# Earlier start for the first sample page-key loads: key slot placement and the waits ahead of them

A Trainium2 kernel in raw Bass, reviewed for correctness before it was run.

## The reference

~~~python
import jax, jax.numpy as jnp
from jax import lax
import numpy as np
D_MODEL = 2048
BATCH = 1
SEQ = 512
DEPTH = 1
DEC_BATCH = 8
DEC_SEQ = 4
PAST_LEN = 2048
PAGE_SIZE = 128
EPS = 1e-6
D_RNN = D_MODEL // 2
LRU_BLOCKS = 16
LRU_BLOCK_W = D_RNN // LRU_BLOCKS
CONV_W = 4
LRU_C = 8.0
MLA_HEADS = 16
Q_LORA = D_MODEL // 4
KV_LORA = D_MODEL // 8
NOPE_DIM = 128
ROPE_DIM = 64
V_DIM = 128
ROPE_THETA = 10000.0
Q_BLOCK = 128
MEM_TOKENS = 256
MEM_HEADS = 4
MEM_HEAD_DIM = D_MODEL // 8
N_BRANCH = 3
PEER_HEADS = 8
PEER_KEYS = 128
PEER_EXPERTS = PEER_KEYS * PEER_KEYS
PEER_KEY_DIM = 128
PEER_TOPK = 16
PEER_BLOCK = 128
kernel_name = "hybrid_rglru_mla_mem_peer_step"
def rmsnorm(x, g):
    xf = x.astype(jnp.float32)
    y = xf * lax.rsqrt(jnp.mean(xf * xf, axis=-1, keepdims=True) + EPS)
    return (y * g.astype(jnp.float32)).astype(x.dtype)
def rope(x, pos):
    half = ROPE_DIM // 2
    inv = ROPE_THETA ** (-jnp.arange(half, dtype=jnp.float32) / half)
    ang = pos.astype(jnp.float32)[:, None] * inv[None, :]
    ang = ang.reshape((ang.shape[0],) + (1,) * (x.ndim - 3) + (half,))
    cos, sin = jnp.cos(ang).astype(x.dtype), jnp.sin(ang).astype(x.dtype)
    x1, x2 = x[..., :half], x[..., half:]
    return jnp.concatenate([x1 * cos - x2 * sin, x1 * sin + x2 * cos], axis=-1)
def causal_conv(xr, conv0, conv_w, conv_b):
    s = xr.shape[1]
    xcat = jnp.concatenate([conv0.astype(xr.dtype), xr], axis=1)
    out = conv_b + sum(xcat[:, k:k + s] * conv_w[k] for k in range(CONV_W))
    return out, xcat[:, s:]
def rglru(xc, h0, w_rec_a, b_rec_a, w_rec_x, b_rec_x, lru_lambda):
    b, s, _ = xc.shape
    xf = xc.astype(jnp.float32)
    xb = xf.reshape(b, s, LRU_BLOCKS, LRU_BLOCK_W)
    r = jax.nn.sigmoid(jnp.einsum('bsni,nij->bsnj', xb, w_rec_a.astype(jnp.float32)).reshape(b, s, D_RNN) + b_rec_a.astype(jnp.float32))
    i = jax.nn.sigmoid(jnp.einsum('bsni,nij->bsnj', xb, w_rec_x.astype(jnp.float32)).reshape(b, s, D_RNN) + b_rec_x.astype(jnp.float32))
    log_a = -LRU_C * r * jax.nn.softplus(-lru_lambda.astype(jnp.float32))
    a = jnp.exp(log_a)
    u = jnp.sqrt(-jnp.expm1(2.0 * log_a)) * (i * xf)
    def step(h, au):
        a_t, u_t = au
        h = a_t * h + u_t
        return h, h
    h_last, hs = lax.scan(step, h0.astype(jnp.float32), (jnp.swapaxes(a, 0, 1), jnp.swapaxes(u, 0, 1)))
    return jnp.swapaxes(hs, 0, 1).astype(xc.dtype), h_last.astype(xc.dtype)
def mla_attend(q_abs, q_pe, ckv, kpe, q_pos, k_pos):
    scale = (NOPE_DIM + ROPE_DIM) ** -0.5
    def one_block(blk):
        qa, qp, pos = blk
        s = (jnp.einsum('bqhc,bkc->bhqk', qa, ckv).astype(jnp.float32)
             + jnp.einsum('bqhr,bkr->bhqk', qp, kpe).astype(jnp.float32)) * scale
        s = jnp.where(k_pos[None, :] <= pos[:, None], s, -jnp.inf)
        p = jax.nn.softmax(s, axis=-1).astype(ckv.dtype)
        return jnp.einsum('bhqk,bkc->bqhc', p, ckv)
    b, sq = q_abs.shape[:2]
    if sq > Q_BLOCK and sq % Q_BLOCK == 0:
        nb = sq // Q_BLOCK
        def split(t):
            return jnp.moveaxis(t.reshape((b, nb, Q_BLOCK) + t.shape[2:]), 1, 0)
        o = lax.map(one_block, (split(q_abs), split(q_pe), q_pos.reshape(nb, Q_BLOCK)))
        return jnp.moveaxis(o, 0, 1).reshape(q_abs.shape)
    return one_block((q_abs, q_pe, q_pos))
def mem_attend(q, k, v):
    s = jnp.einsum('bshd,bmhd->bhsm', q, k).astype(jnp.float32) * (MEM_HEAD_DIM ** -0.5)
    p = jax.nn.softmax(s, axis=-1).astype(v.dtype)
    return jnp.einsum('bhsm,bmhd->bshd', p, v)
def peer(h, w_peer_query, peer_sub_keys, peer_u, peer_v):
    shp = h.shape
    h2 = h.reshape(-1, D_MODEL)
    t = h2.shape[0]
    nb = -(-t // PEER_BLOCK)
    hp = jnp.pad(h2, ((0, nb * PEER_BLOCK - t), (0, 0))).reshape(nb, PEER_BLOCK, D_MODEL)
    def one_block(hb):
        tb = hb.shape[0]
        q = jnp.einsum('td,dhpk->thpk', hb, w_peer_query)
        s = jnp.einsum('thpk,hpnk->thpn', q, peer_sub_keys).astype(jnp.float32)
        s1, i1 = lax.top_k(s[:, :, 0], PEER_TOPK)
        s2, i2 = lax.top_k(s[:, :, 1], PEER_TOPK)
        cand = (s1[..., :, None] + s2[..., None, :]).reshape(tb, PEER_HEADS, PEER_TOPK * PEER_TOPK)
        cidx = (i1[..., :, None] * PEER_KEYS + i2[..., None, :]).reshape(tb, PEER_HEADS, PEER_TOPK * PEER_TOPK)
        top, sel = lax.top_k(cand, PEER_TOPK)
        idx = jnp.take_along_axis(cidx, sel, axis=-1)
        w = jax.nn.softmax(top, axis=-1)
        act = jax.nn.gelu(jnp.einsum('thkd,td->thk', peer_u[idx], hb).astype(jnp.float32))
        return jnp.einsum('thk,thkd->td', (w * act).astype(hb.dtype), peer_v[idx])
    out = lax.map(one_block, hp)
    return out.reshape(-1, D_MODEL)[:t].reshape(shp)
def hybrid_layer(x, mem_k, mem_v, h0, conv0, ckv_past, krope_past,
                 g_mix, w_in, conv_w, conv_b, w_rec_a, b_rec_a, w_rec_x, b_rec_x, lru_lambda, w_o_lru,
                 g_q_a, w_q_b, g_kv_a, w_kv_b, w_o_mla, w_o_mem, w_out,
                 g_ffn, w_peer_query, peer_sub_keys, peer_u, peer_v, g_final):
    b, s, _ = x.shape
    p_len = ckv_past.shape[1]
    h = rmsnorm(x, g_mix)
    proj = h @ w_in
    offsets = np.cumsum([D_RNN, D_RNN, Q_LORA, KV_LORA + ROPE_DIM, MEM_HEADS * MEM_HEAD_DIM]).tolist()
    xr, gr, qa, kva, qm, gates = jnp.split(proj, offsets, axis=-1)
    xc, conv_last = causal_conv(xr, conv0, conv_w, conv_b)
    y_lru, h_last = rglru(xc, h0, w_rec_a, b_rec_a, w_rec_x, b_rec_x, lru_lambda)
    y_lru = y_lru * jax.nn.gelu(gr)
    q_pos = p_len + jnp.arange(s)
    q = jnp.einsum('bsc,chd->bshd', rmsnorm(qa, g_q_a), w_q_b)
    q_nope, q_pe = q[..., :NOPE_DIM], rope(q[..., NOPE_DIM:], q_pos)
    ckv_new = rmsnorm(kva[..., :KV_LORA], g_kv_a)
    krope_new = rope(kva[..., KV_LORA:], q_pos)
    ckv_all = jnp.concatenate([ckv_past.astype(x.dtype), ckv_new], axis=1)
    krope_all = jnp.concatenate([krope_past.astype(x.dtype), krope_new], axis=1)
    k_pos = jnp.arange(p_len + s)
    q_abs = jnp.einsum('bshn,chn->bshc', q_nope, w_kv_b[..., :NOPE_DIM])
    o_lat = mla_attend(q_abs, q_pe, ckv_all, krope_all, q_pos, k_pos)
    o_mla = jnp.einsum('bshc,chv->bshv', o_lat, w_kv_b[..., NOPE_DIM:]).reshape(b, s, MLA_HEADS * V_DIM)
    o_mem = mem_attend(qm.reshape(b, s, MEM_HEADS, MEM_HEAD_DIM), mem_k, mem_v).reshape(b, s, MEM_HEADS * MEM_HEAD_DIM)
    g_l, g_a, g_m = jnp.split(jax.nn.sigmoid(gates), N_BRANCH, axis=-1)
    merged = g_l * (y_lru @ w_o_lru) + g_a * (o_mla @ w_o_mla) + g_m * (o_mem @ w_o_mem)
    x = x + merged @ w_out
    x = x + peer(rmsnorm(x, g_ffn), w_peer_query, peer_sub_keys, peer_u, peer_v)
    return rmsnorm(x, g_final), ckv_new, krope_new, h_last, conv_last
def setup_inputs(seed: int = 0) -> dict:
    key = jax.random.key(seed)
    ks = jax.random.split(key, 40)
    f32 = jnp.float32
    def nrm(k, shape, scale):
        return jax.random.normal(k, shape, f32) * scale
    def gain(k, d):
        return 1.0 + 0.01 * jax.random.normal(k, (d,), f32)
    n_pages = PAST_LEN // PAGE_SIZE
    n_used = DEC_BATCH * n_pages
    n_pool = n_used + (n_used + 3) // 4
    page_table = jax.random.permutation(ks[0], n_pool)[:n_used].reshape(DEC_BATCH, n_pages).astype(jnp.int32)
    in_width = 2 * D_RNN + Q_LORA + KV_LORA + ROPE_DIM + MEM_HEADS * MEM_HEAD_DIM + N_BRANCH * D_MODEL
    a_c = jax.random.uniform(ks[1], (D_RNN,), f32, minval=0.9, maxval=0.999)
    p_a = a_c ** (1.0 / LRU_C)
    lru_lambda = jnp.log(p_a) - jnp.log1p(-p_a)
    return {
        'x_prompt': nrm(ks[2], (BATCH, SEQ, D_MODEL), 1.0),
        'x_sample': nrm(ks[3], (DEC_BATCH, DEC_SEQ, D_MODEL), 1.0),
        'cache_mla_ckv': nrm(ks[4], (n_pool, PAGE_SIZE, KV_LORA), 1.0),
        'cache_mla_krope': nrm(ks[5], (n_pool, PAGE_SIZE, ROPE_DIM), 1.0),
        'cache_mem_k': nrm(ks[6], (DEC_BATCH, MEM_TOKENS, MEM_HEADS, MEM_HEAD_DIM), 1.0),
        'cache_mem_v': nrm(ks[7], (DEC_BATCH, MEM_TOKENS, MEM_HEADS, MEM_HEAD_DIM), 1.0),
        'state_lru_h': nrm(ks[8], (DEC_BATCH, D_RNN), 0.5),
        'state_lru_conv': nrm(ks[9], (DEC_BATCH, CONV_W - 1, D_RNN), 1.0),
        'page_table': page_table,
        'mem_prompt': nrm(ks[10], (BATCH, MEM_TOKENS, D_MODEL), 1.0),
        'g_mix': gain(ks[11], D_MODEL),
        'w_in': nrm(ks[12], (D_MODEL, in_width), D_MODEL ** -0.5),
        'conv_w': nrm(ks[13], (CONV_W, D_RNN), CONV_W ** -0.5),
        'conv_b': nrm(ks[14], (D_RNN,), 0.01),
        'w_rec_a': nrm(ks[15], (LRU_BLOCKS, LRU_BLOCK_W, LRU_BLOCK_W), LRU_BLOCK_W ** -0.5),
        'b_rec_a': nrm(ks[16], (D_RNN,), 0.01),
        'w_rec_x': nrm(ks[17], (LRU_BLOCKS, LRU_BLOCK_W, LRU_BLOCK_W), LRU_BLOCK_W ** -0.5),
        'b_rec_x': nrm(ks[18], (D_RNN,), 0.01),
        'lru_lambda': lru_lambda,
        'w_o_lru': nrm(ks[19], (D_RNN, D_MODEL), D_RNN ** -0.5),
        'g_q_a': gain(ks[20], Q_LORA),
        'w_q_b': nrm(ks[21], (Q_LORA, MLA_HEADS, NOPE_DIM + ROPE_DIM), Q_LORA ** -0.5),
        'g_kv_a': gain(ks[22], KV_LORA),
        'w_kv_b': nrm(ks[23], (KV_LORA, MLA_HEADS, NOPE_DIM + V_DIM), KV_LORA ** -0.5),
        'w_o_mla': nrm(ks[24], (MLA_HEADS * V_DIM, D_MODEL), (MLA_HEADS * V_DIM) ** -0.5),
        'g_mem': gain(ks[25], D_MODEL),
        'w_mem_k': nrm(ks[26], (D_MODEL, MEM_HEADS, MEM_HEAD_DIM), D_MODEL ** -0.5),
        'w_mem_v': nrm(ks[27], (D_MODEL, MEM_HEADS, MEM_HEAD_DIM), D_MODEL ** -0.5),
        'w_o_mem': nrm(ks[28], (MEM_HEADS * MEM_HEAD_DIM, D_MODEL), (MEM_HEADS * MEM_HEAD_DIM) ** -0.5),
        'w_out': nrm(ks[29], (D_MODEL, D_MODEL), D_MODEL ** -0.5),
        'g_ffn': gain(ks[30], D_MODEL),
        'w_peer_query': nrm(ks[31], (D_MODEL, PEER_HEADS, 2, PEER_KEY_DIM), D_MODEL ** -0.5),
        'peer_sub_keys': nrm(ks[32], (PEER_HEADS, 2, PEER_KEYS, PEER_KEY_DIM), PEER_KEY_DIM ** -0.5),
        'peer_u': nrm(ks[33], (PEER_EXPERTS, D_MODEL), D_MODEL ** -0.5),
        'peer_v': nrm(ks[34], (PEER_EXPERTS, D_MODEL), PEER_HEADS ** -0.5),
        'g_final': gain(ks[35], D_MODEL),
    }
def reference(x_prompt, x_sample, cache_mla_ckv, cache_mla_krope, cache_mem_k, cache_mem_v,
              state_lru_h, state_lru_conv, page_table, mem_prompt,
              g_mix, w_in, conv_w, conv_b, w_rec_a, b_rec_a, w_rec_x, b_rec_x, lru_lambda, w_o_lru,
              g_q_a, w_q_b, g_kv_a, w_kv_b, w_o_mla, g_mem, w_mem_k, w_mem_v, w_o_mem, w_out,
              g_ffn, w_peer_query, peer_sub_keys, peer_u, peer_v, g_final):
    weights = (g_mix, w_in, conv_w, conv_b, w_rec_a, b_rec_a, w_rec_x, b_rec_x, lru_lambda, w_o_lru,
               g_q_a, w_q_b, g_kv_a, w_kv_b, w_o_mla, w_o_mem, w_out,
               g_ffn, w_peer_query, peer_sub_keys, peer_u, peer_v, g_final)
    dt = x_prompt.dtype
    b = x_prompt.shape[0]
    mn = rmsnorm(mem_prompt, g_mem)
    mem_k_prompt = jnp.einsum('bmd,dhk->bmhk', mn, w_mem_k)
    mem_v_prompt = jnp.einsum('bmd,dhk->bmhk', mn, w_mem_v)
    y_prompt, ckv_prompt, krope_prompt, lru_h_prompt, lru_conv_prompt = hybrid_layer(
        x_prompt, mem_k_prompt, mem_v_prompt,
        jnp.zeros((b, D_RNN), dt), jnp.zeros((b, CONV_W - 1, D_RNN), dt),
        jnp.zeros((b, 0, KV_LORA), dt), jnp.zeros((b, 0, ROPE_DIM), dt), *weights)
    db = x_sample.shape[0]
    ckv_past = cache_mla_ckv[page_table].reshape(db, -1, KV_LORA)
    krope_past = cache_mla_krope[page_table].reshape(db, -1, ROPE_DIM)
    y_sample, ckv_sample, krope_sample, lru_h_sample, lru_conv_sample = hybrid_layer(
        x_sample, cache_mem_k, cache_mem_v, state_lru_h, state_lru_conv, ckv_past, krope_past, *weights)
    return (y_prompt, y_sample, ckv_prompt, krope_prompt, mem_k_prompt, mem_v_prompt,
            lru_h_prompt, lru_conv_prompt, ckv_sample, krope_sample, lru_h_sample, lru_conv_sample)
_drawn_inputs = setup_inputs
def setup_inputs(seed=0):
    import zlib
    import numpy as np
    out = dict(_drawn_inputs(seed))
    spreads = {}
    factors = {'g_mix': 4.391,
     'b_rec_a': 41.909,
     'b_rec_x': 30.55,
     'g_q_a': 8.0,
     'g_kv_a': 6.3,
     'g_mem': 15.282,
     'g_ffn': 12.156,
     'g_final': 33.813,
     'conv_b': 4.848}
    for name, (base, spread) in spreads.items():
        noise = np.random.default_rng([zlib.crc32(name.encode()), seed]).standard_normal(out[name].shape)
        drawn = base * np.exp(spread * noise) if base else spread * noise
        out[name] = __import__('jax').numpy.asarray(drawn.astype(out[name].dtype))
    for name, factor in factors.items():
        out[name] = (out[name] * factor).astype(out[name].dtype)
    return out
~~~

## The kernel before

This version passed the check below.

Parts that the change does not touch are left out, as marked.

~~~python
from contextlib import ExitStack
import numpy as np
import concourse.bass as bass
from concourse import mybir
F32 = mybir.dt.float32
U32 = mybir.dt.uint32
I32 = mybir.dt.int32
ALU = mybir.AluOpType
ACT = mybir.ActivationFunctionType
AX = mybir.AxisListType
ds = bass.ds
P = 128
D = 2048
SETUP = 16 * 12
KD = D // P
SEQ = 512
NB = 8
NS = 4
SAMP = NB * NS
T = SEQ + SAMP
HALF = T // 2
NRNN = 8
MLA_H = 16
ROPE = 64
PAGES = 16
PAST = PAGES * P
PAIRED = NB // 2
KSLOTS, VSLOTS = 5, 8
MEM = 256
MEM_H = 4
PH = 8
TOPK = 16
EPS = 1e-6
MLA_SCALE = (128 + 64) ** -0.5
MEM_SCALE = 256 ** -0.5
GELU_A = 0.044715
GELU_S = 0.7978845608028654
SLOT = 2048
NROWS = 4
DENSE = 2
EXPERTS = 128 * 128
TILES = {3: 128, 4: 32, 2: 128, 0: 128, 1: 128}
A_TILES, B_TILES = (3, 4), (0, 1, 2)
A_LO, A_N, B_N = 3 * P, P + SAMP, 3 * P
PAIRS = (3, 4, 2, 0, 1)
JOBS = (("u", 3), ("u", 4), ("v", 3), ("v", 4), ("u", 2), ("v", 2), ("v", 0), ("v", 1))
FINAL = (3, 4, 2, 0, 1)
HELD = 88
AHEAD = 48
CHUNK = 32
NBUF = 5
SIX = 126
WRING = 3
RING = 5
TILE = 2048
GR, QM, QA, CKV, KROPE, XR, NPROJ = 0, 8, 16, 20, 22, 23, 31
HT = 0
PROJ = HT + KD * T
OMLA = PROJ + (NPROJ + 1) * T
RINGAT = OMLA + KD * T
SCR = RINGAT + RING * SLOT
NSCR = 7032
ARENA = SCR + NSCR
MN = OMLA
MEMK = MN + KD * MEM
MEMV = MEMK + 8 * MEM
PROJ_ORDER = [XR + c for c in range(8)] + [GR + c for c in range(8)] + [QA, QA + 1, QA + 2, QA + 3, CKV, CKV + 1, KROPE] + [QM + c for c in range(8)]
def proj_pair(n):
    return n % 3 if n < 16 else (n + 1) % 2
class Count:
    def __init__(self, sem):
        self.sem, self.base, self.k, self.i, self.per = sem, 0, 0, None, 0
    def value(self):
        n = self.base + self.k
        return n if self.i is None else self.i * self.per + n
    def up(self, eng, ins):
        self.k += 1
        ins.then_inc(self.sem, 1)
        eng.wait_ge(self.sem, self.value())
    def enter(self, i, per):
        self.base += self.k
        self.k, self.i, self.per = 0, i, per
    def leave(self, n):
        assert self.k == self.per, (self.sem, self.k, self.per)
        self.base += n * self.per
        self.k, self.i = 0, None
class Stream:
    def __init__(self):
        self.n, self.last, self.landed, self.plan = 0, {}, [0] * RING, {}
    def stage(self, name, per, times, dmas=None):
        dmas = dmas or [1] * per
        slots = [(self.n + j) % RING for j in range(per)]
        before = [self.landed[s] for s in slots]
        slack = max([0] + [self.last[s] - (self.n + j - per) for j, s in enumerate(slots) if s in self.last]) if times > 1 else 0
        free = [self.last.get(s, -1) + 1 for s in slots]
        self.plan[name] = dict(base=self.n, per=per, times=times, slots=slots, before=before,
                               step=[16 * d for d in dmas], slack=slack, free=free)
        if times > 1:
            assert per <= RING
        for s, d in zip(slots, dmas):
            self.landed[s] += 16 * d * times
        for j, s in enumerate(slots):
            self.last[s] = self.n + per * (times - 1) + j
        self.n += per * times
CACHE_ORDER = ["cache_k0"] + [f"cache_{x}" for b in range(NB - 1) for x in (f"k{b + 1}", f"v{b}")] + [f"cache_v{NB - 1}"]
def cache_used(name):
    return NPROJ + 16 + CACHE_ORDER.index(name) + 1 + RING
def plan_stream():
    st = Stream()
# ... lines 110 to 115 left out
    for name in CACHE_ORDER:
        st.stage(name, 1, 1)
    st.stage("mla", 4, 4)
    st.plan["end"] = dict(base=st.n, landed=list(st.landed))
    return st.plan
PLAN = plan_stream()
U_TILES = 128
STAGES = (("mla_v", 2), ("merge_a", 80), ("out_a", 16), ("query_a", 16), ("merge_b", 80), ("out_b", 16), ("query_b", 16), ("dense", U_TILES))
FIRST, WEIGHTS = {}, 0
# ... lines 125 to 131 left out
def idx_count(t, r):
    return 4 * PAIRS.index(t) + r // 32 + 1
def build(nc, A, O):
    with ExitStack() as ctx:
        def sb(name, shape, dt=F32):
            return ctx.enter_context(nc.sbuf_tensor(name, shape, dt))
        def sem(name):
            return ctx.enter_context(nc.semaphore(name))
        arena = sb("arena", [P, ARENA])
        cst = sb("cst", [P, 128 * 3])
        vec = sb("vec", [P, 184])
        newmask = sb("newmask", [P, NB * SAMP])
        pages = sb("pages", [P, NB * PAGES], I32)
        psum = ctx.enter_context(nc.psum_tensor("psum", [P, 8, 512], F32))
        ident, swap, causal = (cst[:, 128 * n:128 * n + 128] for n in range(3))
        at = {}
        pos = 0
        for name, n in (("g_mix", 16), ("g_mem", 16), ("g_q", 4), ("g_kv", 2), ("conv_w", 32), ("conv_b", 8),
                        ("b_a", 8), ("b_x", 8), ("lam", 8), ("lane", 1), ("g_ffn_col", 16), ("lane32", 1)):
            at[name] = (pos, n)
            pos += n
        NVEC = pos
        for name, n in (("sp4", 8), ("e", 8), ("y2", 8), ("s", 8), ("nm", 4), ("sum", 4), ("rc", 4), ("lane_at", 1), ("nm_s", 1), ("sum_s", 1), ("rc_s", 1)):
            at[name] = (pos, n)
            pos += n
        assert pos <= 184
        def v(name, j=0, n=None):
            o, m = at[name]
            return vec[:, o + j:o + j + (n or m - j)]
        def region(off, *shape):
            n = int(np.prod(shape))
            r = arena[:, off:off + n]
            if len(shape) == 2:
                return r.rearrange("p (a b) -> p a b", a=shape[0])
            if len(shape) == 3:
                return r.rearrange("p (a b c) -> p a b c", a=shape[0], b=shape[1])
            return r
        def halves(ap):
            return ap.rearrange("p (a b) -> p a b", a=2)
        hT = region(HT, KD, T)
        proj = region(PROJ, NPROJ + 1, T)
        omla = region(OMLA, KD, T)
        mn = region(MN, KD, MEM)
        memk = region(MEMK, 8, MEM)
        memv = region(MEMV, 2, 1024)
        key_slots = [region(RINGAT + n * 1536, 4, 384) for n in range(KSLOTS)]
        VALUES = RINGAT + KSLOTS * 1536
        page_rows = pages[:, :].bitcast(U32)
        group_pages = newmask[:, PAIRED * SAMP:PAIRED * SAMP + 4 * NB].bitcast(I32)
        group_rows = newmask[:, PAIRED * SAMP:PAIRED * SAMP + 4 * NB].bitcast(U32)
        value_slots = [region(VALUES + n * 1024, 4, 256) for n in range(VSLOTS)]
        SOFT = VALUES + VSLOTS * 1024
        assert WRING * SLOT <= KSLOTS * 1536 and SOFT + 512 <= SCR + NSCR
        slots = [region(RINGAT + s * SLOT, SLOT) for s in range(RING)]
        cos = region(SCR, T)
        sin = region(SCR + T, T)
        S0 = SCR + 2 * T
        bd = region(S0, 16, P)
        xp = region(S0 + 2048, SEQ + 3)
        xs = region(S0 + 2048 + 520, NB, NS + 3)
        W = SEQ + NB * 5
        T1, T2, T3, RA, RU = (region(S0 + 2048 + 576 + n * W, W) for n in range(5))
        LOUT = S0 + 2048 + 576 + 5 * W
        h0 = region(LOUT, NRNN, NB)
        hlast = region(LOUT + 64, NRNN, NB + 1)
        assert LOUT + 64 + 72 <= SCR + NSCR
        conv_state = region(MEMV + 2048, NRNN, NB * 3)
        clast = region(MEMV + 2048 + 192, NRNN, (NB + 1) * 3)
        mp = region(S0, 4, MEM)
        mpT = region(S0 + 1024, 2, SEQ)
        sp_p = region(S0 + 2048, MEM)
        sp_T = region(S0 + 2048 + MEM, 2, P)
        x_scale = proj[:, NPROJ, :]
        mem_sq = [region(S0 + 2048 + 576 + n * MEM, MEM) for n in range(8)]
        part_sq = [region(MEMK + n * T, T) for n in range(6)]
        qa_scale, kv_scale = region(MEMK + 6 * T, T), region(S0 + 2048, T)
        assert 8 * MEM <= 4 * W and MEMK + 7 * T <= MEMV + 2048 and T <= 576
        X0 = PROJ + XR * T
        qn = region(X0, 2, T)
        qraw = region(X0 + 2 * T, T)
        qp = region(X0 + 3 * T, T)
        kn = region(X0 + 4 * T, 2, SEQ)
        qabs = region(X0 + 4 * T + 1024, 2, NB, 64)
        assert X0 + 4 * T + 2048 <= OMLA
        vv = region(S0, 4, 256)
        pbuf = region(S0 + 1024, 4, SEQ)
        pT = region(S0 + 1024 + 2048, 4, SEQ)
        qpe = region(X0 + 4 * T + 2048, NB, 64)[0:ROPE]
        ropt = region(S0 + 1024 + 2048 + 2048, T)
        assert S0 + 1024 + 2048 + 2048 + T <= SCR + NSCR and X0 + 4 * T + 2048 + 512 <= OMLA
        spT = region(X0, 17, P)
        os_ = region(X0 + 17 * P, 2, MLA_H * SAMP)
        ob = region(SOFT, 256)
        ckvn = region(SOFT + 256, 256)[0:SAMP]
        assert X0 + 17 * P + 1024 <= X0 + 4 * T + 1024
        sp = region(PROJ + QA * T, PAST + SAMP)
        assert PAST + SAMP <= 4 * T
        ones = sb("ones", [P, P])
        F1 = PROJ + 16 * T
        slot5 = RINGAT + 4 * SLOT
        w_slots = [region(RINGAT + n * SLOT, SLOT) for n in range(WRING)]
        merged_a, merged_b = region(F1, KD, A_N), region(F1, KD, B_N)
        x1_3, x1_4, hf_4 = (region(F1 + KD * A_N + n * D, D) for n in range(3))
        lone = region(SCR, D)
        gain_a = region(slot5, D)
        rows = [region(F1 + KD * B_N, D), region(slot5, D), region(SCR + 2304, D), region(SCR + 2304 + D, D), region(RINGAT + 3 * SLOT, D)]
        hfT_a = omla[:, :, A_LO:T]
        keysT_a = hT[:, :, A_LO:SEQ]
# ... lines 240 to 249 left out
        TK = SCR + 2304 + 2 * D
# ... lines 251 to 254 left out
        tsum_a = region(TK + 4 * P + 2 * SAMP + TOPK, 2 * PH)
        assert TK + 4 * P + 2 * SAMP + TOPK + 2 * PH <= SCR + NSCR
        acts_3, atmp_3 = ones[:, :], pages[:, :].bitcast(F32)
        acts_s, atmp_s, gather4 = newmask[:, 0:32], newmask[:, 32:64], newmask[:, 64:96]
# ... lines 259 to 262 left out
        keysT_b = region(OMLA + KD * B_N, KD, P)
        gain_f = region(RINGAT, D)
        spare = region(OMLA, D)
        acc_s, x1_s = region(PROJ, D), region(PROJ + D, D)
        BK = PROJ + 3 * D
# ... lines 268 to 275 left out
        kept_rest = region(BK + 512, 6, P)
        assert F1 + 2816 + 26 * P == F1 + KD * B_N and BK + D + 2 * B_N <= F1 + 256
        def kept_scores(t, u):
            n = 16 * t + u
            return kept[:, n, :] if n < 26 else kept_rest[:, n - 26, :]
        BX = 3 * D
# ... lines 282 to 286 left out
        atmp_b = region(BX + 1408, 3, P)
        assert BX + 1408 + 384 <= PROJ
        product_buf = region(OMLA + KD * B_N, 2, DENSE, 512)
        v_rows = rows + [hf_b[:, 2, :]]
        acc = [psum[:, 0:4, :], psum[:, 4:8, :]]
        IDX = {3: idx_3, 4: idx_4, 0: idx_b[:, 0, :], 1: idx_b[:, 1, :], 2: idx_b[:, 2, :]}
        WT = {3: w_a[:, 0, :], 4: w_a[:, 1, :], 0: w_b[:, 0, :], 1: w_b[:, 1, :], 2: w_b[:, 2, :]}
        FIN = {3: lone, 4: x1_s, 0: x1_b[:, 0, :], 1: x1_b[:, 1, :], 2: x1_b[:, 2, :]}
        products = nc.dram_tensor("products", (DENSE * P * EXPERTS, 1), F32, kind="Internal").ap()
        product_cols = products.rearrange("(t p e) o -> p t (e o)", t=DENSE, p=P)
        x1_park = nc.dram_tensor("x1_park", (A_N, D), F32, kind="Internal").ap()
        hf4_park = nc.dram_tensor("hf4_park", (SAMP, D), F32, kind="Internal").ap()
# ... lines 299 to 303 left out
            return ap if M < 16 else three(ap)
        def gate(M, j):
            if M < 16:
                return region(SCR + (3 * (M % 2) + j) * A_N, A_N)
            at_ = 12 if j == 2 else 6 * (M % 2) + 3 * j
            return hT[:, at_:at_ + 3, A_LO:SEQ]
        def merge_bank(M, k):
            return psum[:, 2 + 3 * (M % 2) + k, 0:A_N if M < 16 else B_N]
        def gate_bank(M, j):
            return psum[:, (3 * M + j) % 2, 0:A_N if M < 16 else B_N]
        def pair(n):
            return psum[:, 2 * n:2 * n + 2, 0:HALF]
        S = {}
        def s(name):
            if name not in S:
                S[name] = sem(name)
            return S[name]
        ring_landed = [s(f"ring_landed{j}") for j in range(RING)]
        ring_used = s("ring_used")
        block = ctx.enter_context(nc.Block())
        @block.sync
        def _(sp_):
            eng = sp_
            for k in range(4):
                eng.dma_start(hT[:, 4 * k:4 * k + 4, :], A["x_cols"][:, 4 * k:4 * k + 4, :]).then_inc(s(f"x_landed{k}"), 16)
            def tile(name, j, i, src, n=TILE):
                g = PLAN[name]
                if i is None:
                    eng.wait_ge(ring_used, RING + g["free"][j])
                else:
                    eng.wait_ge(ring_used, i * g["per"] + (RING + g["base"] + j + 1 - g["per"] + g["slack"]))
                eng.dma_start(slots[g["slots"][j]][:, 0:n], src).then_inc(ring_landed[g["slots"][j]], 16)
            for n in range(NPROJ):
                tile(f"proj{n}", 0, None, A["w_proj"][PROJ_ORDER[n]])
            for j in range(8):
                tile(f"mem_k{j}", 0, None, A["w_mem_k"][j])
            for j in range(8):
                tile(f"mem_v{j}", 0, None, A["w_mem_v"][j])
            for name in CACHE_ORDER:
                tile(name, 0, None, A["mem_kT" if name[6] == "k" else "mem_v"][int(name[7:])])
            with eng.Fori(0, 4) as i:
                for j in range(4):
                    src = A["w_mla_a" if j % 2 == 0 else "w_mla_b"][ds(i * 2 + j // 2, 1)].squeeze(0)
                    tile("mla", j, i, src, TILE if j % 2 == 0 else 1024)
            eng.wait_ge(s("pages_ready"), 1)
            eng.wait_ge(ring_used, PLAN["end"]["base"] + RING)
            for n in range(4 * PAIRED):
                c = 2 * n + 1
                at_ = (2 * (n // 4) + 1) * PAGES + 4 * (n % 4)
                firsts = [eng.value_load(page_rows[0:1, at_ + j:at_ + j + 1], min_val=0, max_val=(N_POOL - 1) * P) for j in range(4)]
                if c >= KSLOTS:
                    eng.wait_ge(s("keys_used"), (c - KSLOTS) // 2 + 1)
                for j, row in enumerate(firsts):
                    eng.dma_start(key_slots[c % KSLOTS][:, j, :], A["pool_keys"][ds(row, P)]).then_inc(ring_landed[3 + n % 2], 16)
            eng.wait_ge(s("keys_used"), 4 * PAIRED)
            def weights(stage, i, src):
                n = FIRST[stage] + i
                if n >= WRING:
                    eng.wait_ge(s("w_used"), n - WRING + 1)
                eng.dma_start(w_slots[n % WRING], src).then_inc(ring_landed[n % WRING], 16)
            for i in range(2):
                weights("mla_v", i, A["w_mla_v"][i])
            for i in range(80):
                weights("merge_a", i, A["w_merge"][i])
            for i in range(16):
                weights("out_a", i, A["w_out"][i])
            for i in range(16):
                weights("query_a", i, A["w_query"][i])
            for i in range(80):
                weights("merge_b", i, A["w_merge"][i])
            for i in range(16):
                weights("out_b", i, A["w_out"][i])
            for i in range(16):
                weights("query_b", i, A["w_query"][i])
            for n in range(U_TILES):
                weights("dense", n, A["u_cols"][n])
            for turn, t in enumerate(FINAL):
                eng.wait_ge(s("y_done"), turn + 1)
                n = TILES[t]
                eng.dma_start(O["y_tok"][t * P:t * P + n, :], FIN[t][0:n]).then_inc(s("y_stored"), 16)
            eng.wait_ge(s("y_stored"), 80)
        first_row, c = {}, 0
        for job in JOBS:
            first_row[job] = c
            c += TILES[job[1]]
        V0 = first_row["v", 2]
        V_ROWS = len(v_rows)
        def buffer_of(c):
            if c < SIX:
                return c % (NBUF + 1)
            return (c - SIX) % NBUF if c < V0 else (c - V0) % V_ROWS
        places, used_by, landings = [], {}, [0] * V_ROWS
        for c in range(first_row[JOBS[-1]] + TILES[JOBS[-1][1]]):
            b = buffer_of(c)
            landings[b] += 16
            places.append((b, landings[b], used_by.get(b)))
            used_by[b] = c
        def place(c):
            b, landed, _before = places[c]
            return lone if b == NBUF and c < SIX else v_rows[b], s(f"row_landed{b}"), landed
        @block.gpsimd
        def _(pool):
            pool.wait_ge(s("x_rms"), 1)
            pool.wait_ge(ring_used, 31 + RING)
            for k in range(KD):
                pool.tensor_tensor(hT[:, k, :], hT[:, k, :], x_scale, ALU.mult).then_inc(s("x_normed"), 1)
            pool.wait_ge(ring_used, PLAN["end"]["base"] + RING)
            pool.wait_ge(s("pages_ready"), 1)
            def even_keys(n):
                c = 2 * n
                if c >= KSLOTS:
                    pool.wait_ge(s("keys_used"), (c - KSLOTS) // 2 + 1)
                pool.sem_inc(s("turn"), 1)
                for j in range(4):
                    pg = 2 * (n // 4) * PAGES + 4 * (n % 4) + j
                    pool.indirect_dma_start(key_slots[c % KSLOTS][:, j, :], None, A["pool_keys"],
                                            bass.IndirectOffsetOnAxis(ap=page_rows[:, pg:pg + 1], axis=0))\
                        .then_inc(s(f"keys_in{n % 3}"), 16)
            def pair_values(pair_):
                for c in range(8 * pair_, 8 * pair_ + 8):
                    g, e = c % 8 // 2, c % 2
                    if pair_ >= 1:
                        pool.wait_ge(s("values_used"), 4 * (pair_ - 1) + g + 1)
                    G = 4 * (2 * pair_ + e) + g
                    pool.indirect_dma_start(value_slots[c % VSLOTS].rearrange("p j n -> p (j n)"), None, A["pool_values"],
                                            bass.IndirectOffsetOnAxis(ap=group_rows[:, G:G + 1], axis=0))\
                        .then_inc(s(f"values_in{g // 2}"), 16)
            for pair_ in range(PAIRED):
                for g in range(4):
                    if pair_ == 0 and g == 3:
                        pool.wait_ge(s("mla_out"), 17)
                        pair_values(0)
                    even_keys(4 * pair_ + g)
                if pair_ >= 1:
                    pair_values(pair_)
            asked = 0
            for table, t in JOBS:
                if (table, t) == ("u", 4):
                    pool.wait_ge(s("idx_ready"), idx_count(4, 127))
                    for q in range(4):
                        pool.dma_start(idx_s[32 * q:32 * q + 32], idx_4[0:SAMP, 32 * q:32 * q + 32]).then_inc(s("spread"), 16)
                    pool.wait_ge(s("spread"), 128)
                if (table, t) == ("v", 4):
                    pool.wait_ge(s("w_a_ready"), 1)
                    for q in range(4):
                        pool.dma_start(w_s[32 * q:32 * q + 32], w_a[0:SAMP, 1, 32 * q:32 * q + 32]).then_inc(s("spread"), 16)
                n = TILES[t]
                idx = idx_s if t == 4 else IDX[t]
                for r in range(n):
                    c = first_row[table, t] + r
                    row, landed, _n = place(c)
                    if table == "u" and t != 4 and r % 32 == 0:
                        pool.wait_ge(s("idx_ready"), idx_count(t, r))
                    if (table, t, r) == ("v", 0, 0):
                        pool.wait_ge(s("idx_ready"), idx_count(1, 127))
                    before = places[c][2]
                    if c >= V0 and before < V0:
                        pool.wait_ge(s("rows_used"), V0 if places[c][0] == NBUF else before + 1)
                    elif before is not None:
# ... lines 463 to 474 left out
                    if (table, t, r) == ("v", 2, HELD):
                        pool.wait_ge(s("products_stored0"), 256)
                        pool.wait_ge(s("products_stored1"), 256)
                        pool.wait_ge(s("idx_ready"), idx_count(1, 127))
                    if table == "v" and t in (2, 0, 1):
                        if t == 2:
                            upto = max(0, AHEAD * (r + 1 - HELD) // (n - HELD))
# ... lines 482 to 489 left out
        def _(pe):
            mm = nc.tensor.matmul
            def use(name, j, i=None):
                g = PLAN[name]
                n = g["before"][j] + g["step"][j]
                pe.wait_ge(ring_landed[g["slots"][j]], n if i is None else i * g["step"][j] + n)
                return slots[g["slots"][j]]
            def spin(bank, n, width=512):
                for _ in range(n):
# ... lines 499 to 513 left out
            def project(n):
                w = use(f"proj{n}", 0)
                if n >= 3:
                    stored = n - 2 if n < 17 else n - 1
                    pe.wait_ge(s("proj_stored"), stored + RING)
                for k in range(KD):
                    last = cols(pair(proj_pair(n)), w[:, k * P:(k + 1) * P], hT[:, k, :], k == 0, k == KD - 1)
                last.then_inc(ring_used, 1)
            def mem_sums(lo, hi):
                for k in range(lo, hi):
# ... lines 524 to 538 left out
            pe.wait_ge(s("mem_inv"), 1)
            pe.wait_ge(s("proj_stored"), 15 + RING)
            for c in range(6):
                lru_gates(c)
# ... lines 543 to 556 left out
            pe.wait_ge(s("mem_normed"), KD)
            pe.wait_ge(s("proj_stored"), 30 + RING)
            for j in range(8):
                w = use(f"mem_k{j}", 0)
                if j >= 2:
                    pe.wait_ge(s("memk_stored"), j - 1)
                for k in range(KD):
                    last = mm(psum[:, j % 2, 0:MEM], w[:, k * P:(k + 1) * P], mn[:, k, :], start=(k == 0), stop=(k == KD - 1))
                last.then_inc(ring_used, 1)
            pe.wait_ge(s("memk_stored"), 8)
            pe.wait_ge(s("proj_stored"), NPROJ + RING)
            for n in range(2):
                for q in range(4):
                    w = use(f"mem_v{4 * n + q}", 0).rearrange("p (k n) -> p k n", k=4)
                    for m in range(2):
                        for k in range(4):
                            last = mm(psum[:, 2 * n + m, :], mn[:, 4 * q + k, m * P:(m + 1) * P], w[:, k, :],
                                      start=(q == 0 and k == 0), stop=(q == 3 and k == 3))
                    last.then_inc(ring_used, 1)
            pe.wait_ge(s("memv_stored"), 4)
            pe.wait_ge(s("memk_stored"), 8)
# ... lines 578 to 586 left out
            def cache_score(b):
# ... lines 588 to 590 left out
                for h in range(MEM_H):
                    for c in range(2):
                        last = mm(psum[32 * h:32 * h + 32, 3, 0:MEM], proj[:, QM + 2 * h + c, SEQ:T], kT[:, 2 * h + c, :],
                                  start=(c == 0), stop=(c == 1), tile_position=(0, 32 * h))
                last.then_inc(ring_used, 1)
            def mem_turn(u):
                pe.wait_ge(s("mem_probs"), u + 1)
# ... lines 598 to 615 left out
            def cache_weigh(b):
                vc = use(f"cache_v{b}", 0).rearrange("p (m n) -> p m n", m=2)
                pe.wait_ge(s("smem_pT"), b + 1)
                for h in range(MEM_H):
                    for m in range(2):
                        last = mm(psum[32 * h:32 * h + 32, 6, 0:256], sp_T[:, m, 32 * h:32 * h + 32], vc[:, m, h * 256:(h + 1) * 256],
                                  start=(b == 0 and m == 0), stop=(b == NB - 1 and m == 1), tile_position=(0, 32 * h),
                                  skip_group_check=True)
                last.then_inc(ring_used, 1)
            mem_score(0)
            mem_score(1)
# ... lines 627 to 644 left out
            def query(n, m):
                wa = use("mla", 2 * (n % 2), n // 2)
                for k in range(4):
                    last = cols(pair((0, 1, 3)[m]), wa[:, (4 * m + k) * P:(4 * m + k + 1) * P], proj[:, QA + k, :],
# ... lines 649 to 655 left out
            for n in range(8):
                wa = use("mla", 2 * (n % 2), n // 2)
                pe.wait_ge(s("q_stored"), n * 3 + 1)
                for e in range(2):
# ... lines 660 to 666 left out
                query(n, 2)
                wb = use("mla", 2 * (n % 2) + 1, n // 2)
                pe.wait_ge(s("q_stored"), n * 3 + 2)
                def values(lo, hi):
# ... lines 671 to 676 left out
                pe.wait_ge(s("q_stored"), n * 3 + 3)
                mm(pair(3)[:, 0, :], swap, qraw[:, 0:HALF], start=True, stop=True).then_inc(ring_used, 1)
                mm(pair(3)[:, 1, :], swap, qraw[:, HALF:T], start=True, stop=True).then_inc(s("q_swapped"), 1)
                values(2, 4).then_inc(s("kv_ready"), 1)
                if n >= 1:
                    pe.wait_ge(s("q_turned"), n * 3)
                for e in range(2):
                    for c in range(2):
                        last = mm(psum[:, 4, (2 * e + c) * SAMP:(2 * e + c + 1) * SAMP],
                                  wb[:, 512 + 256 * e + P * c:512 + 256 * e + P * c + P], qn[:, e, SEQ:T], start=True, stop=True)
                last.then_inc(ring_used, 1)
                def turn(q):
                    pe.wait_ge(s("mla_probs"), n * 8 + q + 1)
# ... lines 690 to 742 left out
            for p in range(PAIRED):
# ... lines 744 to 747 left out
                for g in range(4):
                    n = 4 * p + g
                    pe.wait_ge(s(f"keys_in{n % 3}"), 64 * (n // 3 + 1))
                    pe.wait_ge(ring_landed[3 + n % 2], PLAN["end"]["landed"][3 + n % 2] + 64 * (n // 2 + 1))
                    kv = [key_slots[(2 * n + e) % KSLOTS] for e in range(2)]
                    for c in range(2):
                        for e in range(2):
# ... lines 755 to 762 left out
                def weigh_pages(g):
                    pe.wait_ge(s("smla_pT"), 5 * p + g + 1)
                    if g == 0 and p >= 1:
                        pe.wait_ge(s("smla_stored"), p)
                    pe.wait_ge(s(f"values_in{g // 2}"), 64 * (p + 1))
# ... lines 768 to 789 left out
            def weight(n):
                pe.wait_ge(ring_landed[n % WRING], PLAN["end"]["landed"][n % WRING] + 16 * (n // WRING + 1))
                return w_slots[n % WRING]
            pe.wait_ge(s("smla_stored"), PAIRED)
# ... lines 794 to 844 left out
            for n in range(4):
                for q in range(4):
                    w = weight(FIRST["out_a"] + 4 * n + q).rearrange("p (k n) -> p k n", k=4)
                    if q == 0 and n >= 2:
                        pe.wait_ge(s("x1_stored"), 2 * (n - 2) + 1)
                    for k in range(4):
                        mm(psum[:, 4 + 2 * (n % 2), :], merged_a[:, 4 * q + k, 0:P], w[:, k, :],
                           start=(q == 0 and k == 0), stop=(q == 3 and k == 3))
                    if q == 0 and n >= 2:
                        pe.wait_ge(s("x1_stored"), 2 * (n - 2) + 2)
                    for k in range(4):
                        last = mm(psum[32 * k:32 * k + 32, 5 + 2 * (n % 2), :], merged_a[:, 4 * q + k, P:P + SAMP], w[:, k, :],
                                  start=(q == 0), stop=(q == 3), tile_position=(0, 32 * k), skip_group_check=True)
                    last.then_inc(s("w_used"), 1)
                    if q == 0 and n >= 1:
                        turn_a(n - 1)
            turn_a(3)
# ... lines 862 to 893 left out
            for n in range(4):
                for q in range(4):
# ... lines 896 to 898 left out
                    for t in B_TILES:
                        if q == 0 and n >= 2:
                            pe.wait_ge(s("x1_stored"), 8 + 3 * (n - 2) + t + 1)
                        for k in range(4):
                            last = mm(psum[:, 3 * (n % 2) + t, :], merged_b[:, 4 * q + k, t * P:(t + 1) * P], w[:, k, :],
                                      start=(q == 0 and k == 0), stop=(q == 3 and k == 3))
                    last.then_inc(s("w_used"), 1)
                    if q < 3 and n >= 1:
                        turn_b(n - 1, (q,))
            turn_b(3)
# ... lines 909 to 927 left out
            for n in range(U_TILES):
                b, k0 = n // 4, 4 * (n % 4)
                w = weight(FIRST["dense"] + n).rearrange("p (k n) -> p k n", k=4)
                for t in range(DENSE):
                    if k0 == 0 and b >= 2:
                        pe.wait_ge(s("products_copied"), DENSE * (b - 2) + t + 1)
                    elif k0 == 0 and t == 0:
# ... lines 935 to 945 left out
        def _(act):
# ... lines 947 to 982 left out
            def conv_input(c):
                act.wait_ge(s("proj_stored"), c + 1 + RING)
                if c >= 1:
                    act.wait_ge(s("conv_done"), c)
# ... lines 987 to 1017 left out
            for k in range(4):
                act.wait_ge(s("proj_stored"), 17 + k + RING)
                a_(part_sq[k], proj[:, QA + k, :], ACT.Square).then_inc(s("qa_squared"), 1)
            for k in range(2):
                act.wait_ge(s("proj_stored"), 21 + k + RING)
                a_(part_sq[4 + k], proj[:, CKV + k, :], ACT.Square).then_inc(s("kv_squared"), 1)
            lru(5)
# ... lines 1025 to 1030 left out
            for c in range(8):
                act.wait_ge(ring_used, 32 + c + RING)
                a_(memk[:, c, :], psum[:, c % 2, 0:MEM], ACT.Copy).then_inc(s("memk_stored"), 1)
            act.wait_ge(s("lru_done"), NRNN)
# ... lines 1035 to 1041 left out
            for n in range(2):
                act.wait_ge(ring_used, 43 + 4 * n + RING)
                for m in range(2):
                    a_(memv[:, m, n * 512:(n + 1) * 512], psum[:, 2 * n + m, :], ACT.Copy).then_inc(s("memv_stored"), 1)
# ... lines 1046 to 1069 left out
            for b in range(NB):
# ... lines 1071 to 1075 left out
                if b >= 1:
                    act.wait_ge(ring_used, cache_used(f"cache_v{b - 1}"))
                a_(sp_T, psum[:, 7, 0:256].rearrange("p (m n) -> p m n", m=2), ACT.Copy).then_inc(s("smem_pT"), 1)
                if b < NB - 1:
# ... lines 1080 to 1247 left out
        def _(dve):
            V = nc.vector
# ... lines 1250 to 1279 left out
            def keep_proj(n):
                dve.wait_ge(ring_used, n + 1 + RING)
                V.tensor_tensor(halves(proj[:, PROJ_ORDER[n], :]), pair(proj_pair(n)), halves(x_scale), ALU.mult).then_inc(s("proj_stored"), 1)
            dve.wait_ge(s("lam_exp"), 1)
# ... lines 1284 to 1297 left out
            def conv(c):
                x = proj[:, XR + c, :]
                xsamp = x[:, SEQ:T].rearrange("p (b k) -> p b k", b=NB)
                dve.wait_ge(s("proj_stored"), c + 1 + RING)
                do(V.tensor_copy(clast[:, c, 0:3], x[:, SEQ - 3:SEQ]))
                do(V.tensor_copy(clast[:, c, 3:].rearrange("p (b k) -> p b k", b=NB), xsamp[:, :, 1:]))
# ... lines 1304 to 1354 left out
            for c in range(6):
                lru(c)
                keep_proj(16 + 2 * c)
                keep_proj(17 + 2 * c)
            dve.wait_ge(s("proj_stored"), 23 + RING)
            norm("qa", pair(2), halves(qa_scale), 4, 512, lambda k: halves(proj[:, QA + k, :]), "g_q")
            norm("kv", pair(3), halves(kv_scale), 2, 256, lambda k: halves(proj[:, CKV + k, :]), "g_kv")
# ... lines 1362 to 1388 left out
            def cache_max(b):
                dve.wait_ge(ring_used, cache_used(f"cache_k{b}"))
                neg_max(psum[:, 3, 0:MEM], v("nm_s"), MEM_SCALE, s("smem_max"))
            def cache_norm(b):
# ... lines 1393 to 1401 left out
            for b in range(NB):
# ... lines 1403 to 1410 left out
                if b % 2 == 1:
                    dve.wait_ge(s("mem_pv"), b + 1)
                    for c in range(2):
                        V.tensor_copy(proj[:, QM + b - 1 + c, 0:SEQ], psum[:, 4 + c, :]).then_inc(s("mem_out"), 1)
            dve.wait_ge(ring_used, cache_used(f"cache_v{NB - 1}"))
            V.tensor_copy(sp_p, psum[:, 6, 0:256]).then_inc(s("smem_probs"), 1)
            dve.wait_ge(s("smem_turned"), NB + 1)
# ... lines 1418 to 1420 left out
            PER = 2 * (1 + 16)
            with dve.Fori(0, 4) as i:
                own.enter(i, 2 * (8 + 8 + 8) + 2 * 1)
                for e2 in range(2):
# ... lines 1425 to 1430 left out
                    for u in range(9):
                        if u == 1:
                            dve.wait_ge(s("q_turned"), n * 3 + 2)
                            dve.wait_ge(ring_used, i * 4 + (PLAN["mla"]["base"] + 2 * e2 + 2 + RING))
                            for e in range(2):
                                for c in range(2):
# ... lines 1437 to 1799 left out
def layouts(np, inp):
# ... lines 1801 to 1810 left out
    A = {"x_cols": feat(x_tok)}
# ... lines 1812 to 1870 left out
    where = np.concatenate([np.arange(SEQ), PAST + np.tile(np.arange(NS), NB)]).astype(np.float32)
# ... lines 1872 to 1876 left out
    A["steps"] = np.tile(np.arange(TOPK, dtype=np.float32), (P, 1))
    return A
N_POOL = 160
OUTS = {"y_tok": (T, D), "ckv": (P, 2, T), "krope": (ROPE, T), "memk": (P, 8, MEM), "memv": (P, 2, 1024),
        "h_last": (P, 8, NB + 1), "conv_last": (P, 8, (NB + 1) * 3)}
def kernel(**inputs):
# ... lines 1883 to 1886 left out
    A = {k: nc.dram_tensor("in_" + k, a.shape, mybir.dt.from_np(a.dtype), kind="ExternalInput").ap() for k, a in arrays.items()}
    O = {k: nc.dram_tensor("out_" + k, shape, F32, kind="ExternalOutput").ap() for k, shape in OUTS.items()}
# ... lines 1889 to 1901 left out
~~~

## The change

The sample attention's first key pages should load while the prompt's MLA loop is still running, instead of after the whole weight ring has drained. The key slots are laid out in a new order so that the first two lie in ring space the `mla` stage never fills, and the third lies in the slot that is released before the others. Each early Pool load then waits on `ring_used` only for the release of the bytes it overwrites. An assertion pins the ring slots that this placement relies on.

~~~diff
--- before.py
+++ after.py
@@ -173,9 +173,10 @@
         omla = region(OMLA, KD, T)
         mn = region(MN, KD, MEM)
         memk = region(MEMK, 8, MEM)
         memv = region(MEMV, 2, 1024)
-        key_slots = [region(RINGAT + n * 1536, 4, 384) for n in range(KSLOTS)]
+        key_slots = [region(RINGAT + n * 1536, 4, 384) for n in (3, 2, 4, 0, 1)]
+        assert len(key_slots) == KSLOTS and PLAN["mla"]["slots"] == [3, 4, 0, 1]
         VALUES = RINGAT + KSLOTS * 1536
         page_rows = pages[:, :].bitcast(U32)
         group_pages = newmask[:, PAIRED * SAMP:PAIRED * SAMP + 4 * NB].bitcast(I32)
         group_rows = newmask[:, PAIRED * SAMP:PAIRED * SAMP + 4 * NB].bitcast(U32)
@@ -345,11 +346,12 @@
                 for j in range(4):
                     src = A["w_mla_a" if j % 2 == 0 else "w_mla_b"][ds(i * 2 + j // 2, 1)].squeeze(0)
                     tile("mla", j, i, src, TILE if j % 2 == 0 else 1024)
             eng.wait_ge(s("pages_ready"), 1)
-            eng.wait_ge(ring_used, PLAN["end"]["base"] + RING)
             for n in range(4 * PAIRED):
                 c = 2 * n + 1
+                if n == 1:
+                    eng.wait_ge(ring_used, PLAN["end"]["base"] + RING)
                 at_ = (2 * (n // 4) + 1) * PAGES + 4 * (n % 4)
                 firsts = [eng.value_load(page_rows[0:1, at_ + j:at_ + j + 1], min_val=0, max_val=(N_POOL - 1) * P) for j in range(4)]
                 if c >= KSLOTS:
                     eng.wait_ge(s("keys_used"), (c - KSLOTS) // 2 + 1)
@@ -406,12 +408,16 @@
             pool.wait_ge(s("x_rms"), 1)
             pool.wait_ge(ring_used, 31 + RING)
             for k in range(KD):
                 pool.tensor_tensor(hT[:, k, :], hT[:, k, :], x_scale, ALU.mult).then_inc(s("x_normed"), 1)
-            pool.wait_ge(ring_used, PLAN["end"]["base"] + RING)
+            pool.wait_ge(ring_used, PLAN["mla"]["base"] + RING)
             pool.wait_ge(s("pages_ready"), 1)
             def even_keys(n):
                 c = 2 * n
+                if n == 1:
+                    pool.wait_ge(ring_used, PLAN["mla"]["base"] + 13 + RING)
+                if n == 2:
+                    pool.wait_ge(ring_used, PLAN["end"]["base"] + RING)
                 if c >= KSLOTS:
                     pool.wait_ge(s("keys_used"), (c - KSLOTS) // 2 + 1)
                 pool.sem_inc(s("turn"), 1)
                 for j in range(4):
~~~

## The check

The check is the build for the chip, then a run in the instruction-level simulator with its race detector on. The run must end, and the outputs must be finite and agree with the reference within bounds. The ways it can end:

A. it passes
B. a data race: two accesses to the same memory (SBUF, PSUM or DRAM) that nothing orders, a PSUM bank conflict among them
C. a semaphore race: a wait that different increments can meet, or an increment or clear that is not ordered with a wait and can change what the wait sees
D. deadlock or hang: instructions wait on each other for ever, whether the build finds the cycle, the simulator stops, or the run times out
E. NaN or inf turns up in an output or on the way
F. wrong values: finite, but they differ from the reference by more than the check allows
G. a read of memory that was never written or still holds another tile's data, or an access out of bounds
H. the build refuses the kernel: no space, an operand or instruction that the hardware rules do not allow, or a check of the builder such as low-precision accumulation
I. the chip stops the program with an error

## The review, before the run

**Geometry.** Ring slots are 2048 columns and key slots are 1536. `PLAN["mla"]["base"]` is 31+16+16 = 63 and 63 % 5 = 3, so the stage uses slots [3, 4, 0, 1] and the new assertion holds. The stage ends at 79. Tiles with j = 1 and 3 load only 1024 columns, so slot 1 is filled only at 2048..3071.

- Key slot 0 is at 4608..6143, all in ring slot 2. Its last tile is 62 (`cache_v7`). Pool waits for 63 + RING. Safe.
- Key slot 1 is at 3072..4607, the unused upper half of slot 1 plus part of slot 2. Sync reaches this load after its last `mla` tile, whose wait is 63 + RING + 12. Safe as memory.
- Key slot 2 is at 6144..7679, in slot 3. Its last tile is the stage's number 12, counting from 0, released by increment 13 on the swap matmul after `query(6, 2)`. Pool waits for base + 13. Safe.
- Key slots 3 and 4 are at 0..1535 and 1536..3071, in slots 0 and 1. Both loads wait for the end of the stage. Safe.

**Readers and later reuse.** PE indexes `key_slots[(2 * n + e) % KSLOTS]`, so the permutation is consistent. `w_slots` are refilled only after `keys_used` reaches 16. `pair_values(0)` follows `even_keys(2)`, which already waits for the end of the stage. Shapes and bounds are unchanged.

**Progress.** PE makes two `ring_used` increments per head pair, 16 over the stage. The new thresholds 63, 76 and 79 (plus RING) are all reached without any key load, so no cycle appears.

**Landing semaphores.** Even keys use `keys_in{n % 3}`, which the weight ring does not touch. Odd keys use `.then_inc(ring_landed[3 + n % 2], 16)`, so n = 0 adds four times 16 to `ring_landed[3]`. That is also the landing semaphore of slot 3, which holds `mla` tile j = 0.

Before the change, `eng.wait_ge(ring_used, PLAN["end"]["base"] + RING)` stood ahead of every odd load. All `mla` landings had therefore been waited for and used before a key could touch this semaphore. For n = 0 that wait is gone.

Let L be `before[0]` of the stage. For i = 3, PE's `use("mla", 0, 3)` waits for `ring_landed[3]` ≥ L + 64. The intended increment is the fourth `mla` load of slot 3, taking the count from L + 48 to L + 64.

Sync issues that load at base + RING + 9 and the following three at +10, +11 and +12. Then, after a `pages_ready` wait and four register loads, it issues the key copies. Increment 12 is PE's release of `wb` for n = 5. In the visible code PE's wait for slot 3 at n = 6 follows that release in program order, since any earlier `query(6, 0)` can sit only in the omitted lines after it.

So nothing sync has waited for implies that the weight tile landed or that PE passed its wait. One key copy finishing first also brings the count to L + 64, and PE would then be free to read `wa` before it arrived.

Issue order on the SP queue does not close this. The Trainium skill's DMA page says completion is not FIFO per issuing engine and warns against two in-flight DMAs sharing a semaphore. The kernel itself follows that rule elsewhere: four `x_landed{k}` for four loads on one queue, alternating semaphores for odd keys, three for even keys.

In a normal run the weight tile has more than a head-pair iteration to land, so values would probably be correct. The ambiguous wait does not depend on that timing, and a race detector should see it.

**Numerics.** No arithmetic changed, and no unwritten bytes are newly read.

**Least trusted place:** the odd load n = 0 on `ring_landed[3]`, issued ahead of the moved `if n == 1` wait. `pages_ready` would help if its producer ran after PE's n = 6 wait.

Chances: A 15%, B 6%, C 73%, D 2%, E 0.5%, F 1.5%, G 1%, H 0.5%, I 0.5%.

Forecast: C

## The result

The version failed with a semaphore race.

~~~text
SemaphoreRace: PE (I-9631) waits for semaphore $103 ring_landed3 >= 256, which can be met by SP (I-198) (incremented it to 256) and also by SP (I-283) (incremented it to 320): on hardware the wait may pass after either.
~~~

## The repair

A later version passed the same check. Against the failing version:

~~~diff
--- before.py
+++ after.py
@@ -343,20 +343,20 @@
             for name in CACHE_ORDER:
                 tile(name, 0, None, A["mem_kT" if name[6] == "k" else "mem_v"][int(name[7:])])
             with eng.Fori(0, 4) as i:
                 for j in range(4):
                     src = A["w_mla_a" if j % 2 == 0 else "w_mla_b"][ds(i * 2 + j // 2, 1)].squeeze(0)
                     tile("mla", j, i, src, TILE if j % 2 == 0 else 1024)
             eng.wait_ge(s("pages_ready"), 1)
             for n in range(4 * PAIRED):
                 c = 2 * n + 1
-                if n == 1:
-                    eng.wait_ge(ring_used, PLAN["end"]["base"] + RING)
+                if n < 2:
+                    eng.wait_ge(ring_used, PLAN["end"]["base"] + RING if n else PLAN["mla"]["base"] + 13 + RING)
                 at_ = (2 * (n // 4) + 1) * PAGES + 4 * (n % 4)
                 firsts = [eng.value_load(page_rows[0:1, at_ + j:at_ + j + 1], min_val=0, max_val=(N_POOL - 1) * P) for j in range(4)]
                 if c >= KSLOTS:
                     eng.wait_ge(s("keys_used"), (c - KSLOTS) // 2 + 1)
                 for j, row in enumerate(firsts):
                     eng.dma_start(key_slots[c % KSLOTS][:, j, :], A["pool_keys"][ds(row, P)]).then_inc(ring_landed[3 + n % 2], 16)
             eng.wait_ge(s("keys_used"), 4 * PAIRED)
             def weights(stage, i, src):
                 n = FIRST[stage] + i
~~~

## Why

**The fault.** Odd key copies signal on a ring landing semaphore: `.then_inc(ring_landed[3 + n % 2], 16)`. For n = 0 that is `ring_landed[3]`, four times. The same semaphore announces the `mla` tiles of ring slot 3, because `PLAN["mla"]["slots"] == [3, 4, 0, 1]` puts tile j = 0 there.

Before the change, `eng.wait_ge(ring_used, PLAN["end"]["base"] + RING)` stood ahead of every odd key copy. The change moved it under `if n == 1:`, so n = 0 was left with no `ring_used` wait of its own.

**The arithmetic.** The stage begins at tile 63. Before it, slot 3 receives tiles 3, 8, ..., 58, which are twelve, so `before[0]` is 12 × 16 = 192. `use("mla", 0, i)` waits for i × 16 + 192 + 16, which is 208, 224, 240 and 256. The message's 256 is therefore the wait for the fourth tile, i = 3, made for PE's trip n = 6. The intended increment raises the count from 240 to 256. The four key copies of n = 0 then add 64, which gives the message's 320.

**The order of events.** The slack works out to 0. Sync issues the i = 3, j = 0 tile once `ring_used` reaches base + RING + 9, and the stage's last tile at base + RING + 12. PE makes two `ring_used` increments per trip, so the twelfth is the release of `wb` in trip n = 5. That comes before PE's use of the fourth tile in trip n = 6.

After `pages_ready` and the register loads, sync was free to issue the key copies. Nothing visible made it wait for the weight tile to land or for PE to pass its wait. From 240, one key copy's 16 also satisfies the wait for 256. The tool's report shows that `pages_ready` did not supply the missing order either. The waits for 208, 224 and 240 belong to trips 0, 2 and 4, which PE has finished by increment 12, so they are not exposed.

**The repair.** The deciding part is the new n = 0 wait, `PLAN["mla"]["base"] + 13 + RING`. Increment 13 is on the swap matmul of trip n = 6, `mm(pair(3)[:, 0, :], swap, ...)`. In PE's program it follows `wa = use("mla", 2 * (n % 2), n // 2)` and `query(n, 2)`, the last slot-3 user of the stage. Trip 7 takes j = 2 and j = 3, which are slots 0 and 1.

The chain is now: weight tile lands, PE passes its wait for 256, the swap matmul increments, sync issues the key copies. No other increment can meet the wait for 256. This is a cure by ordering; it does not merely silence the checker. The n = 1 arm of the conditional keeps the old threshold at the old place and plays no part. The key slot order, the assertion and the pool waits were left alone, and the later version passed with them.

A separate semaphore for the odd keys, in the manner of `keys_in{n % 3}`, would also part the two meanings and keep the earlier issue point, if a semaphore is free for it. That is not run.

**Not settled.** At least two calls emit a wait for 256, the `wa = use(...)` and the `query(n, 2)` of trip n = 6, an omitted `query(6, 0)` would be another, and the message does not say which one I-9631 is. It names an increment to 320 rather than the first key copy's 272; why is not shown. No judgement on values in the failing version is shown.

## On a chip

It could do harm: the Trainium skill's DMA page says that when two DMAs in flight share a semaphore, the later one's engine completions can fill the count before the earlier one has landed, so PE could read part of the previous `mla` tile as `wa` and compute wrong queries. By the thresholds in the code the weight tile can be issued three ring releases before the keys, so it would probably land first; no chip run is shown.

## The review in hindsight

The review was right. The deciding step was to ask what else the moved wait had been protecting, beyond the bytes: "All `mla` landings had therefore been waited for and used before a key could touch this semaphore. For n = 0 that wait is gone." It then placed PE's wait for L + 64 against sync's release points and found increment 12 too early.

It closed the memory side of every key slot first, and so did not take safe bytes for a safe semaphore: key slot 1 was "Safe as memory".

It left L as a symbol. Counting the twelve earlier slot-3 tiles gives 192 and thus the reported 256 and 320; the argument did not need it. The base + 13 release that it checked for `even_keys(1)` is the one the repair uses for the odd load.

## What to carry to other kernels

When a wait is moved or weakened to start a load earlier, list everything it ordered: the bytes the load overwrites, and also the semaphore the load increments. If that semaphore still has a pending waiter for an earlier transfer, and nothing that the issuer or the waiter has waited for implies that this transfer landed, the new increment can meet that wait, even though both transfers are issued from one queue and write different memory. For the semaphore, it is enough either to hold the new load until every such waiter has demonstrably passed, for instance through an increment made on completion by a later instruction of the waiter's own engine, or to give each slot in flight its own semaphore, as the Trainium skill's DMA page advises. Check the order on the bytes separately.
